# A change to a kernel

A Trainium2 kernel in raw Bass. Each change is traced through the code before it is run; then its result is given, and at the end why.

## The inputs

From the reference program:

~~~python
D_MODEL = 1024
BATCH = 1
SEQ = 256
DEPTH = 2
HEAD_DIM = 64
BLOCK = 128
ROPE_THETA = 10000.0
EPS = 1e-6
A_HEADS = 8
IDX_HEADS = 4
IDX_DIM = 64
TOPK_MAX = 256
B_Q_HEADS = 8
B_KV_HEADS = 2
WINDOW = 128
C_HEADS = 8
A_WIDTH = A_HEADS * HEAD_DIM
B_WIDTH = B_Q_HEADS * HEAD_DIM
B_KV_WIDTH = B_KV_HEADS * HEAD_DIM
C_WIDTH = C_HEADS * HEAD_DIM
SPLIT_SIZES = (
    A_WIDTH, A_WIDTH, A_WIDTH, A_WIDTH,
    IDX_HEADS * IDX_DIM, IDX_DIM, IDX_HEADS,
    B_WIDTH, B_KV_WIDTH, B_KV_WIDTH, B_WIDTH,
    C_WIDTH, C_WIDTH, C_WIDTH, C_WIDTH,
    D_MODEL, D_MODEL, D_MODEL,
)
D_IN = int(sum(SPLIT_SIZES))
SPLIT_OFFSETS = [int(o) for o in np.cumsum(SPLIT_SIZES)[:-1]]
CTX_LEN = 256
GRID_W = 64
N_MIXERS = 4
GROUP_W = D_MODEL // N_MIXERS
D_MIX = GROUP_W * N_MIXERS
HG_DK = 64
HG_DV = 64
HG_HEADS = GROUP_W // HG_DV
HG_CHUNK = 64
GA_HEADS = GROUP_W // HEAD_DIM
GA_KV = GA_HEADS // 2
DF_V = 64
DF_QK = DF_V // 2
DF_HEADS = GROUP_W // DF_V
WN_KV = WN_HEADS // 2
def setup_inputs(seed=0):
    out = dict(first_inputs(seed))
    for name, value in second_inputs(seed + 1).items():
        if name != "x":
            out[name + "_2"] = value
    return out
def setup_inputs(seed=0):
    import zlib
    import numpy as np
    out = dict(_drawn_inputs(seed))
    spreads = {}
    factors = {'norm_g': 8.0,
     'b_ada': 7.13,
     'sinks': 8.0,
     'w_br_a': 3.265,
     'w_br_b': 3.764,
     'final_g': 2.832,
     'ctx_2': 4.631,
     'b_ada_2': 8.0,
     'hg_lb_logits_2': 8.0,
     'hg_norm_g_2': 45.002,
     'ga_q_norm_g_2': 8.0,
     'ga_k_norm_g_2': 22.012,
     'df_lambda_2': 8.0,
     'df_subln_g_2': 64.0,
     'wn_sink_2': 64.0}
    for name, (base, spread) in spreads.items():
        noise = np.random.default_rng([zlib.crc32(name.encode()), seed]).standard_normal(out[name].shape)
        drawn = base * np.exp(spread * noise) if base else spread * noise
        out[name] = __import__('jax').numpy.asarray(drawn.astype(out[name].dtype))
    for name, factor in factors.items():
        out[name] = (out[name] * factor).astype(out[name].dtype)
    return out
~~~

## The kernel

This version passes the check below. Parts that the changes do not touch are left out, as marked.

~~~python
from contextlib import ExitStack
import numpy as np
import concourse.bass as bass
from concourse import mybir
F32 = mybir.dt.float32
U32 = mybir.dt.uint32
ALU = mybir.AluOpType
ACT = mybir.ActivationFunctionType
AX = mybir.AxisListType
P = 128
D = 1024
T = 256
KB = D // P
HD = 64
DEPTH = 2
TOPK = T // 4
# ... lines 17 to 23 stand in the diff
W_SCALE = 4 ** -0.5 * 64 ** -0.5
ALPHA = (2.0 * DEPTH) ** 0.25
LAM_INIT = [0.8 - 0.6 * float(np.exp(-0.3 * l)) for l in range(DEPTH)]
# ... lines 27 to 36 left out
    def __init__(self, kind, qt, maps, keys, seq=0):
        self.kind, self.qt, self.maps, self.keys, self.seq = kind, qt, maps, keys, seq
# ... lines 39 to 45 left out
    for kind in ("G", "N"):
# ... lines 47 to 57 left out
def has_unit(item):
    return item[0] in UNIT_KINDS and not (item[0] == "out" and item[2] == (1,))
def weave(jobs, fill):
# ... lines 61 to 64 left out
    for n in range(jobs + 2):
# ... lines 66 to 69 left out
        if n >= 2:
            s.append(("mix", n - 2))
        if 1 <= n <= jobs:
            s.append(("turn", n - 1))
            more()
# ... lines 75 to 86 stand in the diff
    s = [("start",)]
    s += [proj("iq"), proj("ik"), ("rot", "iq", 0), proj("bv"), ("rot", "ik", 0), proj("bq", 0),
          ("dots", 0), proj("bq", 1), ("rot", "bq", 0), ("dots", 1), proj("cq", 0), ("rot", "bq", 1),
          proj("cq", 1), proj("ck", 0)]
    fill = [[proj("ck", 1)], [proj("cv", 0)], [proj("cv", 1)],
            [proj("aq", 0)], [proj("aq", 1), ("rot", "aq", 0)], [proj("ak", 0), ("rot", "aq", 1)],
            [proj("ak", 1), ("rot", "ak", 0)], [proj("av", 0), ("rot", "ak", 1)], [proj("av", 1)]]
    fill += [[proj("gate", i)] for i in range(6)] + [[proj("m", i)] for i in range(4)]
    s += weave(len(JOBS_ONE), fill) + [i for f in fill for i in f]
    s += [("gates",), ("sig", 0)]
# ... lines 97 to 104 stand in the diff
    start = [proj("ff", 0, (1, 0) if ctx_out else both), proj("fb"), proj("hq", 0, own), proj("hi"),
             proj("kk"), ("sq", "bk"), proj("vv"), ("rot", "nk", 0), ("norm", "bk"), proj("bq", 0, own), ("sq", "bq"),
             ("decay",), ("rot", "bk", 0), proj("fv"), ("norm", "bq")]
# ... lines 108 to 128 left out
    jobs = weave(len(jobs_two(ctx_out)), fill)
    s = start + jobs + [i for f in fill for i in f]
    if ctx_out:
        at = max(s.index(("mix", last_differential(jobs_two(True), 0))), s.index(("gate", 0, 0))) + 1
        s[at + 4:at + 4] = [("gate", 0, 1)]
        s[at + 3:at + 3] = [("norm", "f0")]
        s[at:at] = [("sq", "f0")]
# ... lines 136 to 156 stand in the diff
        self.name, self.script, self.reps, self.layer, self.jobs = name, script, reps, layer, jobs
        kinds = [i[0] for i in script]
        n = {}
        events = sum(self.events(i) for i in script)
        units = sum(map(has_unit, script))
        for b in range(BANKS):
            n[f"full{b}"] = n[f"drained{b}"] = len(range(b, events, BANKS))
        for s in range(RING):
            n[f"landed{s}"] = 16 * len(range(s, units, RING))
        for q in ("logits_ready", "exps_done", "probs_ready", "turned", "turns_copied", "mixed", "y_copied"):
            n[q] = len(jobs)
        n["maxed"] = softmaxes(jobs, len(jobs))
        n["rope_done"] = kinds.count("rot")
        n["soft_ready"] = n["sticks_done"] = n["clamped"] = sum(j.kind == "C" for j in jobs)
# ... lines 171 to 177 stand in the diff
        n["dots_ready"] = n["relu_done"] = n["picked"] = kinds.count("dots")
        n["gates_done"], n["y_ready"] = (1, 3) if one else (0, kinds.count("gate"))
        n["sig_done"] = kinds.count("sig")
# ... lines 181 to 189 left out
    def events(self, item):
        kind = item[0]
        if kind == "proj":
# ... lines 193 to 198 stand in the diff
            Section("finale", FINALE), Section("two0", script_two(True), 1, 0, jobs_two(True)),
            Section("two1", script_two(False), 1, 1, jobs_two(False))]
# ... lines 201 to 207 stand in the diff
        self.base = dict(STARTS)
        self.links = 0
    def at(self, name, k):
        count = self.base.get(name, 0) + self.L * self.sec.per.get(name, 0) + k
        assert not isinstance(count, int) or count > 0, (name, k)
        return count
    def fills(self, e):
        return self.at(f"full{e % BANKS}", e // BANKS + 1)
    def linked(self):
        self.n += 1
        return self.links + self.L * self.per_pass + self.n
    def items(self):
        e = u = 0
        self.first, self.unit = {}, {}
# ... lines 222 to 229 stand in the diff
    def run(self, body):
        for sec in SECTIONS:
            self.sec, self.n, self.L = sec, 0, 0
            self.per_pass = LOOP_LINKS.get(self.chain, 0)
# ... lines 234 to 248 left out
        at = f % (2 * q)
# ... lines 250 to 266 left out
def constants():
    eye = np.eye(P, dtype=np.float32)
    i, j = np.indices((P, P))
    common = [eye, np.ones((P, P)), (i // HD == j // HD) * 1.0, -np.ones((P, P)), np.where(i >= j, -1.0, 0.0)]
# ... lines 271 to 274 left out
    one = [rope_matrix(HD, False), np.cos(ang), np.sin(ang), *causal, *[c + np.float32(NEG) for c in causal], swa[1]]
    two = [rope_matrix(HD, True), rope_matrix(HD // 2, True)]
# ... lines 277 to 284 left out
ONE_B, ONE_G, ONE_SINK, ONE_COND, ONE_W = 0, 24, 32, 40, 40 + KB * CONDS
TWO_B, TWO_G, TWO_BETA, TWO_LB, TWO_HN, TWO_QN, TWO_KN, TWO_SUB, TWO_SINK, TWO_LAM, TWO_W = (
    0, 24, 32, 40, 44, 45, 46, 47, 48, 52, 180)
class Memory:
    def __init__(self, sb, psum):
        self.ring = sb("ring", [P, RING, KB * 256])
        self.x = sb("x", [P, 2, KB, T])
        self.u = sb("u", [P, 2, KB, T])
        self.S = sb("S", [P, 2, 1024])
        self.PT = sb("PT", [P, 2, 1024])
        self.raw = sb("raw", [P, 2, 512])
        self.turned = sb("turned", [P, 2, 512])
        self.rs = sb("rs", [P, 512])
# ... lines 298 to 304 stand in the diff
        self.eps = sb("eps", [P, 2])
        self.stat = sb("stat", [P, 2, 5, 8])
        self.small = sb("small", [P, 64])
# ... lines 308 to 314 stand in the diff
        def cut(sizes):
            at, out = 0, {}
            for q, n in sizes:
                out[q] = region[:, at:at + n]
# ... lines 319 to 321 left out
        blocks = lambda a: a.rearrange("p (b t) -> p b t", t=T)
# ... lines 323 to 325 left out
        self.one = {q: blocks(a) if q in ("aq", "ak", "iq", "ik", "bq", "cq", "ck", "gate", "m", "y", "product") else a
                    for q, a in r.items()}
        self.one["av"] = r["av"].rearrange("p (t n) -> p t n", t=2)
# ... lines 329 to 345 stand in the diff
        self.two["fv"] = r["fv"].rearrange("p (k n) -> p k n", n=256)
        self.two["bv"] = r["bv"].rearrange("p (k n) -> p k n", n=128)
        self.two["nv"] = r["nv"].rearrange("p (k n) -> p k n", n=128)
        self.two["bk"] = r["bk"].rearrange("p (s t) -> p s t", s=2)
# ... lines 350 to 357 left out
                   "cos32": t[:, 768:1024], "sin32": t[:, 1024:1280], "window": [t[:, 1280:1792], t[:, 1792:2304]]}
        self.levels = {m: t[:, 2304 + i * P:2304 + (i + 1) * P].bitcast(U32) for i, m in enumerate(LEVELS[1:-1])}
        self.bank = [psum(f"event{b}", [P, 512]) for b in range(BANKS)]
# ... lines 361 to 369 stand in the diff
    return [i[1:] for i in sec.script if i[0] == "rot"]
def value_of(mem, one, job, m, kt):
    b, part = job.maps[m]
# ... lines 373 to 383 left out
def alternate(job):
# ... lines 385 to 387 left out
    half = len(order) // 2
    return [p for pair in zip(order[:half], order[half:]) for p in pair]
def shares_values(job):
    return job.kind in ("B", "G", "N")
def job_blocks(job):
    return [(m * job.keys + kt * P) for m, _, _ in heads_of(job) for kt in range(job.keys // P)]
def program(nc, dram):
    with ExitStack() as ctx:
        mem = Memory(lambda n, s: ctx.enter_context(nc.sbuf_tensor(n, s, F32)),
# ... lines 397 to 403 stand in the diff
        def _(eng):
            stream(eng, sems, mem, dram)
        @block.tensor
# ... lines 407 to 409 left out
        def _(eng):
            scalar(eng, sems, mem, dram)
# ... lines 412 to 417 left out
def bank_semaphores(sems):
    return [sems[f"full{b}"] for b in range(BANKS)], [sems[f"drained{b}"] for b in range(BANKS)]
# ... lines 420 to 422 left out
    return sum(s.reps * unit_count(s) for s in SECTIONS[:SECTIONS.index(sec)])
ROWS = sum(s.reps * unit_count(s) for s in SECTIONS)
def latest(*events):
# ... lines 426 to 432 stand in the diff
    for u in range(RING):
        eng.dma_start(mem.ring[:, u, :], dram["w"][u]).then_inc(sems[f"landed{u}"], 16)
    def body(w, sec):
        units = [(item, e, n) for n, (item, e) in enumerate((i, e) for i, e, u in w.items() if has_unit(i))]
        row = first_row(sec) + w.L * len(units)
        if sec.name == "prologue":
            eng.dma_start(mem.x[:, 0, :, :], dram["x"]).then_inc(sems["x0_in"], 16)
        if sec.name == "finale":
            eng.wait_ge(sems["squares_ready"], w.at("squares_ready", 0))
            eng.dma_start(mem.tables[:, 0:3200], dram["two"]).then_inc(sems["tables_in"], 16)
        for item, e, u in units:
# ... lines 444 to 454 stand in the diff
                eng.wait_ge(full[last % BANKS], w.fills(last))
            slot = u % RING
            eng.dma_start(mem.ring[:, slot, :], dram["w"][row + n]).then_inc(sems[f"landed{slot}"], 16)
        if sec.name == "one":
            eng.wait_ge(sems["squares_ready"], w.at("squares_ready", 4))
            eng.dma_start(mem.par[:, :], dram["par"][w.L + 1]).then_inc(sems["params_in"], 16)
        if sec.name == "prologue":
            eng.dma_start(mem.tables[:, 0:1664], dram["one"]).then_inc(sems["tables_in"], 16)
            eng.dma_start(mem.fin_g[:, :], dram["final_g"]).then_inc(sems["rest_in"], 16)
            eng.dma_start(mem.x[:, 1, :, :], dram["ctx"]).then_inc(sems["rest_in"], 16)
            eng.dma_start(mem.par2[:, :, :], dram["par2"]).then_inc(sems["rest_in"], 16)
    w.run(body)
    eng.wait_ge(sems["x_normed"], w.at("x_normed", 0))
    eng.dma_start(dram["out"], mem.x[:, 0, :, :]).then_inc(sems["stored"], 16)
    eng.wait_ge(sems["stored"], 16)
def tensor(eng, sems, mem):
    full, drained = bank_semaphores(sems)
    mine = sems["pe_links"]
    mm = eng.matmul
    c = mem.common
    def body(w, sec):
        one = sec.name == "one"
# ... lines 477 to 482 left out
        for item, e, u in w.items():
            kind = item[0]
            if kind in UNIT_KINDS and kind != "mv":
# ... lines 486 to 514 stand in the diff
                bank = mem.bank[e % BANKS]
                for k in range(KB):
                    if k % 2 == 0:
                        eng.wait_ge(sems["squares_ready"], w.at("squares_ready", k // 2 + 1))
                    ins = mm(bank[:, 0:T], c["ones"], mem.u[:, 0, k, :], start=k == 0, stop=k == KB - 1)
                ins.then_inc(full[e % BANKS], 1)
            elif kind == "proj":
                _, name, i, seqs = item
                for n, q in enumerate(seqs):
                    if not one and q not in seen:
                        eng.wait_ge(sems["u_ready"], w.at("u_ready", 1 - q if sec.name == "two0" else q - 1))
# ... lines 526 to 541 left out
                    ins.then_inc(full[(e + n) % BANKS], 1)
            elif kind == "rot":
# ... lines 544 to 555 left out
                for ev in latest(e - BANKS, *raw_events):
                    eng.wait_ge(drained[ev % BANKS], w.fills(ev))
                mm(mem.bank[e % BANKS][:, 0:width], R, mem.raw[:, r % 2, 0:width], start=True, stop=True).then_inc(full[e % BANKS], 1)
# ... lines 559 to 618 left out
            elif kind == "turn":
                n, job = item[1], sec.jobs[item[1]]
                eng.wait_ge(sems["probs_ready"], w.at("probs_ready", n + 1))
                S = mem.S[:, n % 2, :]
# ... lines 623 to 636 left out
            elif kind == "mix":
# ... lines 638 to 645 left out
                elif n == 0 or job.kind == "F" and sec.jobs[n - 1].kind != "F":
                    ev = w.first[("proj", "vv" if n == 0 else "fv", 0, (0, 1))]
# ... lines 648 to 670 left out
            elif kind == "merge":
                _, br, half = item
# ... lines 673 to 709 left out
            elif kind == "level":
# ... lines 711 to 713 left out
                if m == 0:
                    ev = w.first[next(i for i in sec.script if i[:2] == ("proj", "hq"))] + q
                    eng.wait_ge(drained[ev % BANKS], w.fills(ev))
                ops = buf["ops"][:, p % 2]
# ... lines 718 to 739 left out
            elif kind == "state":
                ev = w.first[("khatT",)] + 1
# ... lines 742 to 753 left out
            elif kind == "hout":
                q = item[1]
                if q == 0:
                    p = preps.index((0, "qc"))
                    eng.wait_ge(sems["ops_ready"], w.at("ops_ready", p + 1))
                    ev = w.first[("state",)]
                    eng.wait_ge(drained[ev % BANKS], w.fills(ev))
# ... lines 761 to 773 left out
                for b, to, at in spots if q == 0 else []:
                    for d in range(2):
                        for s in range(2):
                            part = slice(HD * s, HD * s + HD)
                            ins = mm(bank[part, at], buf["state"][part, d, b, :],
                                     buf["ops"][part, p % 2, d, b, to * P:(to + 1) * P], start=False, stop=d == 1,
                                     skip_group_check=True)
                ins.then_inc(full[e % BANKS], 1)
            elif kind in ("mean", "var"):
                q = item[1]
                if kind == "mean":
                    ev = w.first[("out", 3, (q,))]
                    eng.wait_ge(drained[ev % BANKS], w.fills(ev))
# ... lines 787 to 793 left out
                ins.then_inc(full[e % BANKS], 1)
    eng.wait_ge(sems["consts_in"], 16)
    Walk(eng, "pe_links").run(body)
def scalar(eng, sems, mem, dram):
    full, drained = bank_semaphores(sems)
    mine = sems["act_links"]
    act = eng.activation
    def body(w, sec):
        one = sec.name == "one"
# ... lines 803 to 807 left out
        if sec.name == "two0":
            eng.wait_ge(sems["small_a"], 2)
            act(mem.small[:, 8:16], mem.small[:, 0:8], ACT.Exp)
            act(mem.small[:, 20:24], mem.small[:, 16:20], ACT.Exp).then_inc(sems["small_b"], 1)
        for item, e, u in w.items():
            kind = item[0]
            if kind == "stats":
                eng.wait_ge(full[e % BANKS], w.fills(e))
# ... lines 816 to 818 left out
                eng.wait_ge(sems["rs_ready"], w.at("rs_ready", 1))
            elif kind == "start":
                for k in range(KB):
# ... lines 822 to 831 stand in the diff
                if name in ("av", "bv", "cv", "hi", "fv", "vv"):
                    continue
                for n, q in enumerate(seqs):
                    ev = e + n
                    eng.wait_ge(full[ev % BANKS], w.fills(ev))
# ... lines 837 to 846 left out
                    if one:
                        if (name, i) in ropes:
                            act(raw, bank[:, :], func, scale=scale).then_inc(drained[ev % BANKS], 1)
                            eng.wait_ge(drained[ev % BANKS], w.fills(ev))
                        else:
                            dst = buf[name][:, 2 * i:2 * i + 2, :]
                            act(dst, split2(bank), func, scale=scale).then_inc(drained[ev % BANKS], 1)
                            eng.wait_ge(drained[ev % BANKS], w.fills(ev))
                    elif name == "kk":
# ... lines 856 to 858 left out
                        act(raw_n[:, 0:256] if q == 0 else buf["nk"][:, 1, :], bank[:, 256:512], func)\
                            .then_inc(drained[ev % BANKS], 1)
                        eng.wait_ge(drained[ev % BANKS], w.fills(ev))
                    elif (name, i) in ropes and q == 0:
                        act(raw, bank[:, :], func, scale=scale).then_inc(drained[ev % BANKS], 1)
                        eng.wait_ge(drained[ev % BANKS], w.fills(ev))
                    else:
# ... lines 866 to 870 left out
                        act(dst, split2(bank), func, scale=scale).then_inc(drained[ev % BANKS], 1)
                        eng.wait_ge(drained[ev % BANKS], w.fills(ev))
# ... lines 873 to 879 left out
            elif kind == "logits":
                n, job = item[1], sec.jobs[item[1]]
                eng.wait_ge(sems["turned"], w.at("turned", n - 1))
                S = mem.S[:, n % 2, :]
# ... lines 884 to 892 left out
                else:
                    eng.wait_ge(sems["maxed"], w.at("maxed", softmaxes(sec.jobs, n + 1)))
# ... lines 895 to 916 left out
            elif kind == "gates":
                g = buf["gate"][:, :, :]
                act(g, g, ACT.Silu).then_inc(sems["gates_done"], 1)
# ... lines 920 to 929 left out
            elif kind == "sq":
                eng.wait_ge(sems["normed"], w.at("normed", sqs.index(item[1])))
                if item[1] in ("f0", "f1"):
                    eng.wait_ge(sems["y_copied"], w.at("y_copied", last_differential(sec.jobs, int(item[1][1])) + 1))
                act(split2(mem.rs), norm_source(mem, item[1], ropes), ACT.Square).then_inc(sems["sq_done"], 1)
                eng.wait_ge(sems["sq_done"], w.at("sq_done", sqs.index(item[1]) + 1))
            elif kind == "norm":
                eng.wait_ge(full[e % BANKS], w.fills(e))
# ... lines 938 to 947 left out
            elif kind == "prep" and item[2] != 0:
                p = preps.index(item[1:])
                eng.wait_ge(sems["gaps_ready"], w.at("gaps_ready", p + 1))
                act(buf["gaps"], buf["gaps"], ACT.Exp).then_inc(sems["decays_ready"], 1)
                eng.wait_ge(sems["decays_ready"], w.at("decays_ready", p + 1))
            elif kind == "khatT":
                for d in range(2):
                    eng.wait_ge(full[(e + d) % BANKS], w.fills(e + d))
# ... lines 956 to 958 left out
            elif kind == "hout":
                eng.wait_ge(full[e % BANKS], w.fills(e))
# ... lines 961 to 966 left out
            elif kind == "var":
                q = item[1]
                eng.wait_ge(full[e % BANKS], w.fills(e))
# ... lines 970 to 974 left out
                for k in range(KB):
                    beta = mem.par2[:, sec.layer, TWO_BETA + k:TWO_BETA + k + 1]
                    ins = act(mem.x[:, q, k, :], mem.x[:, q, k, :], ACT.Identity, bias=beta)
                ins.then_inc(sems["x_normed"], 1)
# ... lines 979 to 985 stand in the diff
            .then_inc(sems["squares_ready"], 1)
    Walk(eng, "act_links").run(body)
# ... lines 988 to 992 left out
    return job.kind in ("B", "N")
# ... lines 994 to 1013 left out
def vector(eng, sems, mem):
    full, drained = bank_semaphores(sems)
    mine = sems["dve_links"]
    tt, ts, stt = eng.tensor_tensor, eng.tensor_scalar, eng.scalar_tensor_tensor
    def small_parameters(w):
        s, par = mem.small, mem.par2
# ... lines 1020 to 1034 left out
        eng.memset(s[:, 60:61], 0.0).then_inc(sems["small_a"], 1)
        eng.wait_ge(sems["small_b"], 1)
        e0, e1 = s[:, 8:12], s[:, 12:16]
        tt(s[:, 48:52], e0, e1, ALU.add).then_inc(mine, 1)
# ... lines 1039 to 1047 left out
        tt(s[:, 48:52], s[:, 8:12], s[:, 12:16], ALU.add).then_inc(mine, 1)
# ... lines 1049 to 1051 left out
        ts(s[:, OML:OML + 8], s[:, LB:LB + 8], -1.0, 1.0, ALU.mult, ALU.add).then_inc(mine, 1)
        eng.wait_ge(mine, w.linked())
        for l in range(DEPTH):
            stt(out=s[:, NLAM + l:NLAM + l + 1], in0=s[:, 21 + 2 * l:22 + 2 * l], scalar=-LAM_INIT[l],
                in1=s[:, 20 + 2 * l:21 + 2 * l], op0=ALU.add, op1=ALU.subtract).then_inc(mine, 1)
            eng.wait_ge(mine, w.linked())
            ts(s[:, QN8 + l:QN8 + l + 1], par[:, l, TWO_QN:TWO_QN + 1], HD ** -0.5, None, ALU.mult).then_inc(mine, 1)
            eng.wait_ge(mine, w.linked())
            ts(s[:, SUBG + l:SUBG + l + 1], par[:, l, TWO_SUB:TWO_SUB + 1], 1.0 - LAM_INIT[l], None, ALU.mult).then_inc(mine, 1)
            eng.wait_ge(mine, w.linked())
    def body(w, sec):
        one, l = sec.name == "one", sec.layer
# ... lines 1064 to 1070 left out
        if one:
            eng.wait_ge(sems["params_in"], w.at("params_in", 0))
            tt(mem.mod[:, :, 0], mem.mod_next[:, :, 0], mem.par[:, ONE_B:ONE_B + 24], ALU.add).then_inc(mine, 1)
            eng.wait_ge(mine, w.linked())
            stt(out=mem.gs[:, :], in0=mem.mod[:, KB:2 * KB, 0], scalar=1.0, in1=mem.par[:, ONE_G:ONE_G + KB],
                op0=ALU.add, op1=ALU.mult).then_inc(mine, 1)
            eng.wait_ge(mine, w.linked())
# ... lines 1078 to 1120 stand in the diff
                    stt(out=mem.u[:, 0, k, :], in0=mem.x[:, 0, k, :], scalar=mem.gs[:, k:k + 1],
                        in1=mem.rs[:, 0:T], op0=ALU.mult, op1=ALU.mult).then_inc(sems["u_scaled"], 1)
                    eng.wait_ge(sems["u_scaled"], w.at("u_scaled", k + 1))
# ... lines 1124 to 1130 left out
            elif kind == "proj" and item[1] in (("av", "bv", "cv") if one else ("hi", "fv", "vv")):
                _, name, i, seqs = item
                for n, q in enumerate(seqs):
                    eng.wait_ge(full[(e + n) % BANKS], w.fills(e + n))
# ... lines 1135 to 1146 left out
            elif kind == "rot":
# ... lines 1148 to 1152 left out
                eng.wait_ge(full[e % BANKS], w.fills(e))
                sine = mem.t1["sin"] if one else mem.t2["sin32" if name in ("fq", "fk") else "sin64"]
                dst = mem.turned[:, r % 2, 0:width].rearrange("p (b t) -> p b t", t=T)
                tt(dst, bank[:, 0:width].rearrange("p (b t) -> p b t", t=T), wide(sine, width // T), ALU.mult).then_inc(drained[e % BANKS], 1)
# ... lines 1157 to 1159 left out
            elif kind == "logits":
# ... lines 1161 to 1166 left out
                if mask is None:
                    eng.tensor_reduce(stat[:, 0, 0:nm], mem.LG[:, 0:nm * K].rearrange("p (m k) -> p m k", m=nm),
                                      AX.X, ALU.max).then_inc(mine, 1)
                    eng.wait_ge(mine, w.linked())
                else:
                    for m in range(nm):
# ... lines 1173 to 1175 left out
                        eng.tensor_tensor_reduce(out=logits, in0=logits, in1=mask, scale=1.0, scalar=TAKEN,
                                                 op0=ALU.add, op1=ALU.max, accum_out=stat[:, 0, m:m + 1]).then_inc(mine, 1)
# ... lines 1178 to 1190 left out
            elif kind == "soft":
                n, job = item[1], sec.jobs[item[1]]
                nm, K, stat = len(job.maps), job.keys, mem.stat[:, n % 2]
                S = mem.S[:, n % 2, :]
# ... lines 1195 to 1206 left out
                if job.kind == "F":
# ... lines 1208 to 1210 left out
                    for m in range(0, nm, 2):
                        first = S[:, m * K:(m + 1) * K]
# ... lines 1213 to 1252 left out
            elif kind == "gate":
                q, part = item[1:]
                y, g = buf["y"][:, q], buf["g"][:, q]
                if part == 0:
                    for i in range(4):
                        own = next(j for j in sec.script if j[:3] == ("proj", "g", i))
                        ev = w.first[own] + own[3].index(q)
# ... lines 1260 to 1289 left out
            elif kind == "merge":
                _, br, half = item
# ... lines 1292 to 1310 left out
            elif kind == "out":
                _, i, seqs = item
                for n, q in enumerate(seqs):
                    eng.wait_ge(full[(e + n) % BANKS], w.fills(e + n))
                    for j in range(2):
                        b = 2 * i + j
                        cond = 0 if one else q
# ... lines 1318 to 1332 left out
            elif kind == "decay":
                for q in ("ff", "fb"):
                    ev = w.first[next(i for i in sec.script if i[:2] == ("proj", q))]
# ... lines 1336 to 1363 left out
            elif kind == "prep":
                _, s, m = item
                p = preps.index((s, m))
                ops, gaps = buf["ops"][:, p % 2], buf["gaps"]
# ... lines 1368 to 1372 left out
                ev = w.first[next(i for i in sec.script if i[:2] == ("proj", "hq"))] + (s if m != "khat" else 0)
# ... lines 1374 to 1387 left out
            elif kind == "level":
                _, q, m = item
                for t in range(2):
                    eng.wait_ge(full[(e + t) % BANKS], w.fills(e + t))
# ... lines 1392 to 1401 left out
            elif kind == "state":
                eng.wait_ge(full[e % BANKS], w.fills(e))
                eng.tensor_copy(buf["state"].rearrange("p d b n -> p (d b n)"), bank[:, 0:256]).then_inc(drained[e % BANKS], 1)
                eng.wait_ge(drained[e % BANKS], w.fills(e))
            elif kind == "mean":
                q = item[1]
                eng.wait_ge(full[e % BANKS], w.fills(e))
                mean = mem.turned[:, q, 0:T]
                ts(mean, bank[:, 0:T], 1.0 / D, None, ALU.mult).then_inc(drained[e % BANKS], 1)
                eng.wait_ge(drained[e % BANKS], w.fills(e))
                tt(mem.x[:, q], mem.x[:, q], wide(mean, KB), ALU.subtract).then_inc(sems["centred"], 1)
# ... lines 1413 to 1422 left out
    def pick_keys(w, qt):
# ... lines 1424 to 1426 left out
        ts(mem.small[:, 0:4], o["bv"][:, qt, P:P + 4], W_SCALE, None, ALU.mult).then_inc(mine, 1)
        eng.wait_ge(mine, w.linked())
        for h in range(4):
            at = 512 * (h % 2) + h // 2 * K
            stt(out=score, in0=mem.PT[:, qt, at:at + K], scalar=mem.small[:, h:h + 1],
                in1=score if h else mem.t1["causal"][qt], op0=ALU.mult, op1=ALU.add).then_inc(mine, 1)
# ... lines 1433 to 1439 left out
            eng.wait_ge(mine, w.linked())
        tt(work, work, score, ALU.not_equal).then_inc(mine, 1)
        eng.wait_ge(mine, w.linked())
# ... lines 1443 to 1448 stand in the diff
    Walk(eng, "dve_links").run(body)
def pool(eng, sems, mem):
    full, drained = bank_semaphores(sems)
    mine = sems["pool_links"]
    tt = eng.tensor_tensor
    def strict(t):
        v = t[:, 0:1024].rearrange("p (s n) -> p s n", s=4)[:, :, 0:P]
        return eng.affine_select(out=v, in_=v, compare_op=ALU.is_gt, fill=0.0, base=0, pattern=[[0, 4], [1, P]],
                                 channel_multiplier=-1)
    def body(w, sec):
        one = sec.name == "one"
# ... lines 1460 to 1464 left out
        for item, e, u in w.items():
            kind = item[0]
            if kind == "rot":
# ... lines 1468 to 1471 left out
                shape = lambda a: a[:, r % 2, 0:width].rearrange("p (b t) -> p b t", t=T)
# ... lines 1473 to 1475 left out
                tt(shape(mem.raw), shape(mem.raw), wide(cosine, width // T), ALU.mult).then_inc(mine, 1)
# ... lines 1477 to 1488 left out
                tt(dst, shape(mem.raw), shape(mem.turned), ALU.add).then_inc(sems["rope_done"], 1)
# ... lines 1490 to 1504 left out
            elif kind == "prep" and item[2] != 0:
# ... lines 1506 to 1509 left out
                gaps = buf["gaps"]
                if m in ("khat", "qc"):
                    F, G = buf["FG"][:, 1 if m == "khat" else 0, 0], buf["FG"][:, 1 if m == "khat" else 0, 1]
                    ends = lambda a: a[:, :, T:T + 1].broadcast_to([P, 2, T])
                    if m == "khat":
                        tt(gaps[:, 0], ends(F), F[:, :, 1:T + 1], ALU.subtract).then_inc(mine, 1)
# ... lines 1516 to 1542 left out
def unit_of(sec, item, layer, w):
    kind = item[0]
# ... lines 1545 to 1548 left out
        at = {"prologue": 0, "one": 1 + layer, "two0": 3}[sec.name]
        name, l = order[at]
        return cols(w[name][l], span(item[1] * 256, 256))
    if sec.name == "one":
        if kind == "merge":
            _, br, half = item
# ... lines 1555 to 1578 left out
def kernel(**inputs):
# ... lines 1580 to 1582 left out
    blocks = lambda a: a.reshape(-1, P).T
# ... lines 1584 to 1605 left out
    dram = {q: nc.dram_tensor("in_" + q, a.shape, F32, kind="ExternalInput").ap() for q, a in arrays.items()}
    dram["out"] = nc.dram_tensor("out", (P, KB, T), F32, kind="ExternalOutput").ap()
# ... lines 1608 to 1610 left out
~~~

## The check

Each version is built for the chip and then run in the instruction-level simulator with its race detector on. The run must end, and the outputs must be finite and agree with the reference within bounds. A version can fail by a data race, a semaphore race, a deadlock, NaN or inf, wrong values, a read of memory that it has not written, or a refusal by the build. The simulator fills memory that was never written with NaN and refuses most reads of bytes that still belong to an earlier tile.

## Change 1, to the kernel above

~~~diff
--- before.py
+++ after.py
@@ -17,7 +17,7 @@
 RING = 5
 BANKS = 3
 CONDS = 2
-DIRECT = 6
+STRIPS = 4
 CREDIT = 2
 NEG = -1e30
 TAKEN = -3e38
@@ -75,12 +75,13 @@
     return s
 def modulate(s, at, lag):
     out = []
-    later = [min(a + lag, ([*at, len(s)])[i + 1], len(s) - 1) for i, a in enumerate(at)]
-    second = [min(a + lag // 4, b) for a, b in zip(at, later)]
     for n, item in enumerate(s):
-        out += [item] + [("mv", i) for i, a in enumerate(second) if at[i] < a == n] \
-            + [("ada", i) for i, a in enumerate(later) if a == n] + [("mva", i) for i, a in enumerate(at) if a == n] \
-            + [("mv", i) for i, a in enumerate(second) if at[i] == a == n]
+        out.append(item)
+        for g, a in enumerate(at):
+            if a == n:
+                out += [("mva", 2 * g), ("mva", 2 * g + 1)]
+            if a + lag == n:
+                out.append(("ada", g))
     return out
 def script_one():
     proj = lambda name, i=0: ("proj", name, i, (0,))
@@ -97,8 +98,8 @@
     s += [proj("m", i) for i in range(4, 8)] + [("sig", 1), ("merge", 0, 0), ("merge", 0, 1)]
     s += [proj("m", i) for i in range(8, 12)] + [("sig", 2), ("merge", 1, 0), ("merge", 1, 1)]
     s += [("merge", 2, 0), ("merge", 2, 1)] + [("out", i, (0,)) for i in range(4)]
-    beside = [n for n, i in enumerate(s) if i[:2] == ("proj", "m") or i[0] == "merge"]
-    return modulate(s, beside[3:15], 3) + [("stats",)]
+    heavy = [n for n, i in enumerate(s) if i[0] in ("proj", "merge", "out")]
+    return modulate(s, heavy[5::7][:6], 2) + [("stats",)]
 def script_two(ctx_out):
     both, own = (0, 1), (0, 1) if ctx_out else (0,)
     proj = lambda name, i=0, seqs=both: ("proj", name, i, seqs)
@@ -136,21 +137,18 @@
         last = len(jobs_two(True)) - 1
         s.insert(s.index(("mix", last)), ("out", 1, (0,)))
         s.insert(s.index(("mix", last - 1)), ("out", 0, (0,)))
-        step = len(jobs) // 10
-        s = modulate(s, [len(start) + step * i for i in range(10)], 8)
+        step = len(jobs) // 6
+        s = modulate(s, [len(start) + step * i for i in range(6)], 3)
         s += [("sq", "f1"), ("out", 2, (0,)), ("norm", "f1"), ("gate", 1, 1), ("out", 3, (0,))]
         end = [("out", 0, (1,)), ("mean", 0), ("out", 1, (1,)), ("out", 2, (1,)), ("var", 0), ("out", 3, (1,))]
-        s += modulate_end(end)
+        s += end
         return s + [("mod", 1), ("feed", 0, "next"), ("mean", 1), ("var", 1), ("feed", 1, "next")]
     s += [("sq", "f0"), ("norm", "f0"), ("gate", 0, 1)]
     return s + [("out", i, own) for i in range(4)] + [("mean", 0), ("var", 0)]
 def last_differential(jobs, seq):
     return max(n for n, j in enumerate(jobs) if j.kind == "F" and j.seq == seq)
-def modulate_end(s):
-    return [s[0], ("mva", 10), s[1], ("mv", 10), s[2], ("ada", 10), ("mva", 11), s[3], ("mv", 11), s[4], ("ada", 11), *s[5:]]
-PROLOGUE = [(q, i + (q == "mv")) for i in range(-1, 12) for q in ("mv", "ada") if 0 <= i + (q == "mv") < 12]
-PROLOGUE = [j for i in PROLOGUE for j in ([("mva", i[1]), i] if i[0] == "mv" else [i])]
-PROLOGUE.insert(24, ("stats",))
+PROLOGUE = [i for g in range(6) for i in (("mva", 2 * g), ("mva", 2 * g + 1), ("ada", g))]
+PROLOGUE.insert(9, ("stats",))
 FINALE = [("mod", 0), ("feed", 1), ("final",)]
 class Section:
     def __init__(self, name, script, reps=1, layer=0, jobs=()):
@@ -171,7 +169,6 @@
         one = name == "one"
         n["params_in"] = 16 if one or name == "prologue" else 0
         n["cond_ready"] = int(one or name == "prologue")
-        n["sums_ready"] = kinds.count("mv")
         n["rs_ready"] = kinds.count("stats")
         n["u_scaled"] = KB if one else 0
         n["u_ready"] = KB if one else kinds.count("feed")
@@ -193,6 +190,8 @@
             return len(item[3])
         if kind == "out":
             return len(item[2])
+        if kind == "mva":
+            return item[1] % 2
         return {"ada": 1, "stats": 1, "rot": 1, "merge": 2, "norm": 1, "level": 2, "khatT": 2, "state": 1,
                 "hout": 1, "mean": 1, "var": 1}.get(kind, 0)
 SECTIONS = [Section("prologue", PROLOGUE), Section("one", script_one(), DEPTH, 0, JOBS_ONE),
@@ -201,7 +200,7 @@
 STARTS = {"rope_done": CREDIT, "normed": 1, "x_normed": 1, "ops_ready": 1}
 for _q in ("logits_ready", "exps_done", "probs_ready", "turned", "turns_copied", "mixed", "y_copied"):
     STARTS[_q] = CREDIT
-LOOP_LINKS = {"dve_links": 196, "act_links": 8, "pool_links": 8}
+LOOP_LINKS = {"dve_links": 100, "act_links": 8, "pool_links": 8}
 class Walk:
     def __init__(self, eng, chain):
         self.eng, self.chain = eng, chain
@@ -222,8 +221,8 @@
         for item in self.sec.script:
             self.first[item] = e
             self.unit[item] = u
-            if item[0] == "mv" or item[0] == "out" and not has_unit(item):
-                self.unit[item] = self.unit[("mva", item[1]) if item[0] == "mv" else ("out", item[1], (0,))]
+            if item[0] == "out" and not has_unit(item):
+                self.unit[item] = self.unit[("out", item[1], (0,))]
             yield item, e, self.unit[item]
             e += self.sec.events(item)
             u += has_unit(item)
@@ -298,7 +297,9 @@
         self.mod = sb("mod", [P, 24, CONDS])
         self.mod_next = sb("mod_next", [P, 24, CONDS])
         self.gs = sb("gs", [P, KB])
-        self.cond = sb("cond", [P, KB, CONDS])
+        self.cond_raw = sb("cond_raw", [P, KB, CONDS])
+        self.cond = sb("cond", [P, KB, 32])
+        self.strips = sb("strips", [P, 512])
         self.par = sb("par", [P, ONE_W])
         self.par2 = sb("par2", [P, DEPTH, TWO_W])
         self.fin_g = sb("fin_g", [P, KB])
@@ -308,7 +309,7 @@
         self.credit = sb("credit", [P, 16])
         self.consts = sb("consts", [P, 5 * P])
         self.tables = sb("tables", [P, 3200])
-        REGION = 23312
+        REGION = 22800
         region = sb("region", [P, REGION])
         self.common = {q: self.consts[:, i * P:(i + 1) * P] for i, q in enumerate(SQUARES)}
         self.ones_col = self.common["ones"][:, 0:1]
@@ -329,17 +330,15 @@
         self.one["cv"] = r["cv"].rearrange("p (t n) -> p t n", t=2)
         self.one["bv"] = r["bv"].rearrange("p (t n) -> p t n", t=2)
         self.merged = blocks(region[:, 0:2048])
-        self.one["sums"] = region[:, 2048:3072].rearrange("p (i v n) -> p i v n", i=2, v=CONDS)
         t = self.tables
         c = {"R": t[:, 0:128], "cos": t[:, 128:384], "sin": t[:, 384:640], "causal": [t[:, 640:768], t[:, 768:1024]],
              "causal2": [t[:, 1024:1152], t[:, 1152:1408]], "swa": [t[:, 640:768], t[:, 1408:1664]]}
         self.t1 = c
         r = cut([("ff", 1024), ("fb", 1024), ("hq", 1024), ("FG", 2 * 2 * 2 * 258), ("hi", 1024), ("bq", 1024),
                  ("bk", 512), ("bv", 512), ("nq", 1024), ("nk", 512), ("nv", 512), ("fq", 1024), ("fk", 1024),
-                 ("fv", 1024), ("y", 4096), ("att", 2048), ("gaps", 1024), ("ops", 2048), ("state", 256), ("sums", 256 * CONDS)])
+                 ("fv", 1024), ("y", 4096), ("att", 2048), ("gaps", 1024), ("ops", 2048), ("state", 256)])
         sq = lambda a: a.rearrange("p (s b t) -> p s b t", s=2, t=T)
         self.two = {q: sq(r[q]) for q in ("ff", "fb", "hq", "bq", "nq", "fq", "y")}
-        self.two["sums"] = r["sums"].rearrange("p (i v n) -> p i v n", i=1, v=CONDS)
         self.two["g"] = sq(region[:, 0:4096])
         self.two["FG"] = r["FG"].rearrange("p (s d b t) -> p s d b t", s=2, d=2, t=258)
         self.two["hi"] = r["hi"].rearrange("p (k n) -> p k n", n=256)
@@ -361,9 +360,6 @@
         self.LG = psum("logits", [P, 1024])
         self.TR = psum("turns", [P, 1024])
         self.out = psum("mixed_out", [P, 512])
-def sums_of(mem, sec, i):
-    sums = (mem.two if sec.name == "two0" else mem.one)["sums"]
-    return sums[:, i % sums.shape[1]]
 def wide(ap, n):
     return ap.unsqueeze(1).broadcast_to([P, n, ap.shape[-1]])
 def rope_of(sec):
@@ -397,7 +393,7 @@
                      lambda n, s: ctx.enter_context(nc.psum_tensor(n, s, F32)))
         names = sorted({q for sec in SECTIONS for q in sec.per}) + [
             "pe_links", "dve_links", "act_links", "pool_links", "consts_in", "cond_in", "x0_in", "rest_in", "tables_in", "stored",
-            "small_a", "small_b"]
+            "small_a", "small_b", "cond_zeroed"]
         sems = {q: ctx.enter_context(nc.semaphore(q)) for q in names}
         block = ctx.enter_context(nc.Block())
         @block.sync
@@ -426,7 +422,7 @@
     return sorted({e % BANKS: e for e in sorted(events)}.values())
 def stream(eng, sems, mem, dram):
     full, drained = bank_semaphores(sems)
-    eng.dma_start(mem.cond[:, :, :], dram["cond"]).then_inc(sems["cond_in"], 16)
+    eng.dma_start(mem.cond_raw[:, :, :], dram["cond"]).then_inc(sems["cond_in"], 16)
     w = Walk(eng, None)
     eng.dma_start(mem.consts[:, :], dram["common"]).then_inc(sems["consts_in"], 16)
     eng.dma_start(mem.par[:, :], dram["par"][0]).then_inc(sems["params_in"], 16)
@@ -444,11 +440,8 @@
             n = u + RING if u + RING < len(units) else len(units) + u % RING
             if first_row(sec) + (sec.reps - 1) * len(units) + n >= ROWS:
                 continue
-            if sec.name == "prologue":
-                last = w.first[("ada", item[1])]
-                eng.wait_ge(full[last % BANKS], w.fills(last))
-            elif item[0] == "mva":
-                eng.wait_ge(sems["sums_ready"], w.at("sums_ready", item[1] + 1))
+            if item[0] == "mva":
+                eng.wait_ge(full[e % BANKS], w.fills(e))
             else:
                 again = item[:2] + ((1,),)
                 last = w.first[again] if again in w.first else e + sec.events(item) - 1
@@ -486,29 +479,28 @@
                 slot = u % RING
                 eng.wait_ge(sems[f"landed{slot}"], w.at(f"landed{slot}", 16 * (u // RING + 1)))
                 wt = mem.ring[:, slot, :]
-            if kind == "ada":
-                i, prologue = item[1], sec.name == "prologue"
-                if not prologue:
-                    eng.wait_ge(sems["sums_ready"], w.at("sums_ready", i + 1))
+            if kind == "mva":
+                i = item[1]
+                if i == 0:
+                    eng.wait_ge(sems["cond_ready"], w.at("cond_ready", 0 if sec.name == "two0" else 1))
+                if i % 2 == 0 and (sec.name != "prologue" or e >= BANKS):
+                    eng.wait_ge(drained[e % BANKS], w.fills(e - BANKS))
+                bank, half = mem.bank[e % BANKS], slice(256 * (i % 2), 256 * (i % 2) + 256)
+                for k in range(KB):
+                    j = k % STRIPS
+                    ins = mm(bank[32 * j:32 * j + 32, half], mem.cond[:, k, :], wt[:, k * 256:(k + 1) * 256],
+                             start=i % 2 == 0 and k < STRIPS, stop=i % 2 == 1 and k >= STRIPS, skip_group_check=True,
+                             tile_position=(0, 32 * j))
+                if i % 2 == 1:
+                    ins.then_inc(full[e % BANKS], 1)
+            elif kind == "ada":
+                ev = w.first[("mva", 2 * item[1] + 1)]
+                eng.wait_ge(drained[ev % BANKS], w.fills(ev))
                 if sec.name != "prologue" or e >= BANKS:
                     eng.wait_ge(drained[e % BANKS], w.fills(e - BANKS))
                 bank = mem.bank[e % BANKS]
-                if prologue:
-                    slot = w.unit[("mv", i)] % RING
-                    eng.wait_ge(sems["cond_ready"], w.at("cond_ready", 1))
-                    eng.wait_ge(sems[f"landed{slot}"], w.at(f"landed{slot}", 16 * (w.unit[("mv", i)] // RING + 1)))
-                    for j in range(2):
-                        for k in range(DIRECT, KB):
-                            at = k * 256 + j * P
-                            mm(bank[:, j * CONDS:j * CONDS + 1], mem.ring[:, slot, at:at + P], mem.cond[:, k, 0:1],
-                               start=j == 0 and k == DIRECT, stop=False, skip_group_check=True)
-                    eng.wait_ge(sems["sums_ready"], w.at("sums_ready", i + 1))
-                    for j in range(2):
-                        ins = mm(bank[:, j * CONDS:j * CONDS + 1], sums_of(mem, sec, i)[:, 0, j * P:(j + 1) * P],
-                                 c["ones"][:, 0:1], start=False, stop=True, skip_group_check=True)
-                else:
-                    ins = mm(bank[:, :], c["ones"], sums_of(mem, sec, i).rearrange("p v n -> p (v n)"),
-                             start=True, stop=True)
+                for b in range(4):
+                    ins = eng.transpose(bank[:, b * P:(b + 1) * P], mem.strips[:, b * P:(b + 1) * P], c["ident"])
                 ins.then_inc(full[e % BANKS], 1)
             elif kind == "stats":
                 eng.wait_ge(drained[e % BANKS], w.fills(e - BANKS))
@@ -822,10 +814,11 @@
                     eng.wait_ge(sems["u_scaled"], w.at("u_scaled", k + 1))
                     act(mem.u[:, 0, k, :], mem.u[:, 0, k, :], ACT.Identity, bias=mem.mod[:, k, 0:1]).then_inc(sems["u_ready"], 1)
                     eng.wait_ge(sems["u_ready"], w.at("u_ready", k + 1))
-                eng.wait_ge(sems["sums_ready"], w.at("sums_ready", 0))
+                for b in range(BANKS):
+                    eng.wait_ge(drained[b], w.at(f"drained{b}", 0))
                 eng.wait_ge(sems["params_in"], w.at("params_in", 0))
-                act(mem.cond[:, :, :].rearrange("p k c -> p (k c)"), mem.par[:, ONE_COND:ONE_COND + KB * CONDS],
-                    ACT.Silu).then_inc(sems["cond_ready"], 1)
+                act(mem.cond[:, :, 0:CONDS],
+                    mem.par[:, ONE_COND:ONE_COND + KB * CONDS].rearrange("p (k c) -> p k c", c=CONDS), ACT.Silu).then_inc(sems["cond_ready"], 1)
                 eng.wait_ge(sems["cond_ready"], w.at("cond_ready", 1))
             elif kind == "proj":
                 _, name, i, seqs = item
@@ -979,7 +972,8 @@
                 eng.wait_ge(sems["x_normed"], w.at("x_normed", q + 1))
     eng.wait_ge(sems["cond_in"], 16)
     eng.wait_ge(sems["small_a"], 1)
-    act(mem.cond[:, :, :], mem.cond[:, :, :], ACT.Silu).then_inc(sems["cond_ready"], 1)
+    eng.wait_ge(sems["cond_zeroed"], 1)
+    act(mem.cond[:, :, 0:CONDS], mem.cond_raw[:, :, :], ACT.Silu).then_inc(sems["cond_ready"], 1)
     eng.wait_ge(sems["x0_in"], 16)
     for i in range(4):
         act(mem.u[:, 0, 2 * i:2 * i + 2, :], mem.x[:, 0, 2 * i:2 * i + 2, :], ACT.Square)\
@@ -1078,43 +1072,17 @@
         for item, e, u in w.items():
             kind = item[0]
             bank = mem.bank[e % BANKS]
-            if kind == "ada":
-                i = item[1]
+            if kind == "mva" and item[1] % 2 == 1:
                 eng.wait_ge(full[e % BANKS], w.fills(e))
-                if sec.name == "prologue":
-                    eng.tensor_copy(mem.mod_next[:, 2 * i:2 * i + 2, 0],
-                                    bank[:, 0:2 * CONDS].rearrange("p (b c) -> p b c", c=CONDS)[:, :, 0])\
-                        .then_inc(drained[e % BANKS], 1)
-                    eng.wait_ge(drained[e % BANKS], w.fills(e))
-                else:
-                    own = sums_of(mem, sec, i).rearrange("p v (b n) -> p (v b) n", n=P)
-                    tt(own, bank[:, :].rearrange("p (g n) -> p g n", n=P), wide(mem.common["ident"], 2 * CONDS),
-                       ALU.mult).then_inc(drained[e % BANKS], 1)
-                    eng.wait_ge(drained[e % BANKS], w.fills(e))
-                    for v in range(CONDS):
-                        ins = eng.tensor_reduce(mem.mod_next[:, 2 * i:2 * i + 2, v], own[:, 2 * v:2 * v + 2, :], AX.X, ALU.add)
-                    ins.then_inc(mine, 1)
-                    eng.wait_ge(mine, w.linked())
-            elif kind in ("mva", "mv"):
-                i, slot = item[1], u % RING
-                if kind == "mva" and i == 0 and (one or sec.name == "prologue"):
-                    eng.wait_ge(sems["cond_ready"], w.at("cond_ready", 1))
-                eng.wait_ge(sems[f"landed{slot}"], w.at(f"landed{slot}", 16 * (u // RING + 1)))
-                blocks = DIRECT if sec.name == "prologue" else KB
-                for k in range(blocks // 2) if kind == "mva" else range(blocks // 2, blocks):
-                    wk = mem.ring[:, slot, k * 256:(k + 1) * 256]
-                    for v in range(1 if sec.name == "prologue" else CONDS):
-                        total, factor = sums_of(mem, sec, i)[:, v, :], mem.cond[:, k, v:v + 1]
-                        if k == 0:
-                            ins = ts(total, wk, factor, None, ALU.mult)
-                        else:
-                            ins = stt(out=total, in0=wk, scalar=factor, in1=total, op0=ALU.mult, op1=ALU.add)
-                    if k < blocks - 1:
-                        ins.then_inc(mine, 1)
-                        eng.wait_ge(mine, w.linked())
-                if kind == "mv":
-                    ins.then_inc(sems["sums_ready"], 1)
-                    eng.wait_ge(sems["sums_ready"], w.at("sums_ready", i + 1))
+                eng.tensor_copy(mem.strips[:, :], bank[:, :]).then_inc(drained[e % BANKS], 1)
+                eng.wait_ge(drained[e % BANKS], w.fills(e))
+            elif kind == "ada":
+                g = item[1]
+                eng.wait_ge(full[e % BANKS], w.fills(e))
+                parts = bank[:, :].rearrange("p (b j n) -> p b n j", b=4, j=STRIPS)
+                eng.tensor_reduce(mem.mod_next[:, 4 * g:4 * g + 4, :], parts[:, :, 0:CONDS, :], AX.X, ALU.add)\
+                    .then_inc(drained[e % BANKS], 1)
+                eng.wait_ge(drained[e % BANKS], w.fills(e))
             elif kind == "start":
                 eng.wait_ge(sems["rs_ready"], w.at("rs_ready", 0))
                 for k in range(KB):
@@ -1443,6 +1411,7 @@
         pick = o["pick"][:, 0:P] if qt == 0 else o["pick"][:, P:P + T]
         stt(out=pick, in0=work, scalar=-NEG, in1=mem.t1["causal2"][qt], op0=ALU.mult, op1=ALU.add).then_inc(sems["picked"], 1)
         eng.wait_ge(sems["picked"], w.at("picked", qt + 1))
+    eng.memset(mem.cond[:, :, :], 0.0).then_inc(sems["cond_zeroed"], 1)
     eng.memset(mem.eps[:, 0:1], 1e-6)
     eng.memset(mem.eps[:, 1:2], 1e-5).then_inc(sems["small_a"], 1)
     eng.wait_ge(sems["consts_in"], 16)
~~~

### Trace

1. Hunks in order.
- Constants: `DIRECT` leaves, `STRIPS = 4` enters.
- `modulate`: emits `("mva", 2g), ("mva", 2g+1)` after position `a`, and `("ada", g)` after `a + lag`.
- `script_one`, `script_two`: six groups, lags 2 and 3. `modulate_end` goes. `PROLOGUE` becomes 18 items plus stats.
- Section counts: `sums_ready` goes. `events` gives mva `item[1] % 2`. `LOOP_LINKS` goes from 196 to 100.
- Memory: `cond_raw`, a wider `cond` and `strips` enter. `REGION` becomes 22800 and the sums views go.
- Semaphore `cond_zeroed` enters.
- Stream: the mva reload now waits on `full`.
- Tensor: mva becomes eight matmuls in column strips, ada becomes four transposes.
- Scalar: `start` waits on all `drained`, and SiLU writes `cond[:, :, 0:2]`.
- Vector: mva odd copies to `strips`, ada reduces. A memset of `cond` is added.

2. Script positions in `one`. Heavy items: 8 early projections, 9 from the first fills, 6 gate, 4 m (27), then 4 m (31), 2 merges (33), 4 m (37), 4 merges (41), 4 outs (45). `heavy[5::7]` gives indices 5, 12, 19, 26, 33, 40, six groups. Index 40 is the last merge and two items later stands an out, so the last ada is emitted. Spacing is at least 7 against a lag of 2, so each ada precedes the next pair.

3. `two0`: positions are `len(start) + step*i`, i to 5, lag 3. Does ada g precede mva 2g+2? That needs step above 3, so at least 24 items in `jobs`. The job list is left out; the old code divided the same list by ten. Nothing printed contradicts it.

4. Events in the prologue: g=0 has mva e=0 and ada e=1; g=1 has 2 and 3; g=2 has 4 and 5; stats is 6; g=3 has 7 and 8; g=5 has 11 and 12. An even mva yields e without advancing it, so the odd one has the same e and bank. The mva at e=2 needs no drain wait. The ada at e=3 waits `drained[0]` for event 0. The mva at e=4 waits bank 1, event 1. Stats at 6 waits event 3. No count is below 1. In later sections `e - BANKS` negative gives the carried base, all earlier drains of that bank.

5. PSUM bits. Even mva, k=0..3: start=True on quadrant j=k, columns 0:256, clearing that quadrant's bits over the whole bank. k=4..7 add on those columns. Odd mva, k=0..3: start=False on columns 256:512, where the bits are clear, so it overwrites and sets them; k=4..7 add. Could an odd start clear the first half? `start=i % 2 == 0 and k < STRIPS` is false there. The Trainium skill's PSUM page gives exactly this first-matmul-only idiom for disjoint columns of one bank and quadrant. Both items are adjacent and no other event takes that bank between them.

6. Operand shapes: lhsT `cond[:, k, :]` is [128,32], rhs [128,256], output [32,256] at partition 32j. `tile_position=(0, 32*j)` agrees with the output start, and all matmuls use the same row tile, so the row-tile collision does not arise. Half 0 never sees stop=True, but `skip_group_check=True` is given and the last-matmul flag has no effect on the bits.

7. Are all bytes of `strips` finite? Four quadrants times two halves fill [128,512]. Rows 32j+2 onward are products with zero from `eng.memset(mem.cond[:, :, :], 0.0)`. ACT waits `cond_zeroed` before writing `0:CONDS`, and PE waits `cond_ready`, so the memset is ordered before PE. The later SiLU writes only columns 0:2.

8. Arithmetic. Transpose b places strip row 32j+v at column bP+32j+v. `"p (b j n) -> p b n j"` with b=4, j=4 makes n=32; slice n 0:2 and reduction over j give [P,4,2], matching `mod_next[:, 4g:4g+4, :]`. Columns 512g to 512g+511 are units 2g and 2g+1 of 256, so block 4g+b is right. fp32 transposes into an fp32 bank are legal and nothing accumulates in them. `c["ident"]` is in `consts`, waited on before the walk. The DVE instruction has one PSUM input.

9. Strips hazards. DVE writes after `full` of the odd mva; PE reads after `drained[ev]`. Next write: DVE has by then passed ada g, where it waited for `full` of the transposes. Closed by that wait, given the order of steps 2 and 3.

10. Removed `sums_ready` guarded `cond` against the next SiLU. Now readers are PE matmuls, each covered by an odd mva's full, then DVE's drained. ACT waits `w.at(f"drained{b}", 0)` on all three banks, covering every one. Can a later increment satisfy it early? PE fills a bank in the new section only after its base drain count, so no. Can it block for ever? It awaits only events of the earlier section, which need nothing from this start. PE's first mva in `one` waits `cond_ready` at 1, incremented in start; in `two0` it waits the base.

11. Ring. The even unit's reload waits `full[e]`, which rises only after the odd unit. Is the odd weight already in flight? Unit u+1 was requested when unit u-4 was done, before this wait. No cycle. Rows: 12 mva per section before and after, in ascending order, so section row counts stay. In `two0` the slot of out 0 is held to `("out", 0, (1,))`; at most four later units may be needed before it. The last pair now sits at 5*step, earlier than the first inserted out, and mva 10 and 11 leave the tail, so no mva falls inside this hold.

12. Links: old DVE mva and mv used 7 per unit, 84 in all, and ada 12; 196 - 96 = 100. The new handlers take no link.

13. Space. The `two` cut: 3072+2064+1024 = 6160; bq, bk, bv 8208; nq, nk, nv 10256; fq, fk, fv 13328; y 17424; att 19472; gaps 20496; ops 22544; state 22800, exactly `REGION`. The `one` cut's sizes are left out. SBUF words: ring 10240, x and u 8192, S and PT 4096, raw and turned 2048, rs 512, mod pair 96, gs 8, cond_raw 16, cond 256, strips 512, par 56, par2 360, fin_g 8, eps 2, stat 80, small 64, credit 16, consts 640, tables 3200, region 22800. Total 53202 words, 212808 bytes. The limit is about 208 KiB, leaving next to nothing. Rounding each tensor to 32 bytes adds only 24 for eps. It fits, narrowly.

14. Neighbours: the tensor_copy and the reduce each increment drained and are waited on by DVE, so `mod_next` is complete before the section-start add reads it. PE accumulations k and k+4 are in program order, and matmuls complete in that order.

15. Weighing: no certain fault found. The riskiest access is the second half's start=False accumulation, closed by the even unit's bit clear; next is ACT's rewrite of `cond`, closed by the three drained waits. Residual risk lies in the narrow SBUF margin, the unseen `one` cut and the builder's view of the tile position. The forecast is that the version passes.

Verdict before the run: it passes the check (chance of passing: 83 in 100).

### Result

The version passed the check. It also gave the right result on a Trainium2 chip.

## Why change 1 passed

A near version failed with a data race:

~~~text
RaceCondition: Single-core race (core 0)
WRITE(strips) without proper synchronization with prior op READ(strips) which is PE instruction #33, but this WRITE is only synchronized with PE instructions through #32.
Prior Instruction I-754 :  PE Matmult wait:S[drained0]>=1 out=[dt.float32@event2_set:[[512, 128], [1, 128]]] in=[dt.float32@consts_set:[[640, 128], [1, 128]], dt.float32@strips_set:[[512, 128], [1, 128]]] start_tensor_calc=True stop_tensor_calc=True is_transpose=True tile_size=(128, 128) tile_position=(0, 0) 
[cut]
~~~

From that version to this one:

~~~diff
--- before.py
+++ after.py
@@ -148,8 +148,6 @@
 def last_differential(jobs, seq):
     return max(n for n, j in enumerate(jobs) if j.kind == "F" and j.seq == seq)
-PROLOGUE = [("mva", 0), ("mva", 1)]
-for _g in range(1, 6):
-    PROLOGUE += [("mva", 2 * _g), ("mva", 2 * _g + 1), ("ada", _g - 1)]
-PROLOGUE += [("stats",), ("ada", 5)]
+PROLOGUE = [i for g in range(6) for i in (("mva", 2 * g), ("mva", 2 * g + 1), ("ada", g))]
+PROLOGUE.insert(9, ("stats",))
 FINALE = [("mod", 0), ("feed", 1), ("final",)]
 class Section:
~~~

`mem.strips` is a single SBUF buffer: every odd `mva` writes it and every `ada` reads it. It could most easily have broken where the DVE copy `eng.tensor_copy(mem.strips[:, :], bank[:, :])` of one group meets the PE transposes of the previous group.

The script order prevents that. `PROLOGUE = [i for g in range(6) for i in (("mva", 2 * g), ("mva", 2 * g + 1), ("ada", g))]` puts `ada` g before the next pair. The DVE therefore waits on `full` of event `ada` g, which the last of the four transposes increments, before it copies again. In the other direction, PE waits `drained[ev % BANKS]` of the odd `mva`.

The near version built `("mva", 2 * _g), ("mva", 2 * _g + 1), ("ada", _g - 1)`, with two pairs ahead of `("ada", 0)`. Four `mva` items of eight matmuls are PE instructions 1 to 32. The second strips copy waited only for those, while transpose #33 still had to read group 0. The message says this: the write is "only synchronized with PE instructions through #32". Its `wait:S[drained0]>=1` orders the first copy before the read, not the read before the second copy. The rule, that a reader must be ordered before the next write, comes from the message; the order comes from the code.

The trace in hindsight. The forecast was right. Step 9 decided it, with step 4 for the prologue order; it names the wait that the near version lacked. Step 15 ranks the second half's accumulation and the `cond` rewrite as riskiest instead of `strips`, though both are closed. Step 3 is false in "That needs step above 3, so at least 24 items". With step 3 and lag 3, both fall on the same `n`, and the loop over `g` emits `("ada", g)` before the next `mva` pair, so step 3 and 18 entries suffice. The job list is left out, so step 3 rested on it, as did part of step 11 (where the outs fall); the `one` cut in step 13 is unseen too. The pass settles the build's acceptance of the space and of `tile_position`. The chip run gave the right result.

To carry over. When a change stages results through one unbuffered SBUF tile between two engines, check in every section's script that the writer waits for the reader's last instruction before the next write, not just that the reader waits for the writer.
